# A change to a kernel

A Trainium2 kernel in raw Bass. Each change is traced through the code before it is run; then its result is given, and at the end why.

## The inputs

From the reference program:

~~~python
D_MODEL = 1024
BATCH = 1
SEQ = 256
DEPTH = 1
MOBA_HEADS = 8
HEAD_DIM = 64
MOBA_WIDTH = MOBA_HEADS * HEAD_DIM
MOBA_BLOCK = 256
MOBA_TOPK = 3
MOBA_Q_CHUNK = 32
ROPE_THETA = 500000.0
ROPE_DIM = HEAD_DIM // 4
RWKV_HEADS = 8
RWKV_WIDTH = RWKV_HEADS * HEAD_DIM
RWKV_DECAY_LORA = 64
RWKV_AAA_LORA = 64
RWKV_GATE_LORA = 128
RWKV_SHIFT_WIDTH = 3 * RWKV_WIDTH + RWKV_DECAY_LORA + RWKV_AAA_LORA + RWKV_GATE_LORA
GN_EPS = 64e-5
IN_SIZES = (MOBA_WIDTH, MOBA_WIDTH, MOBA_WIDTH, RWKV_SHIFT_WIDTH, 2 * D_MODEL)
IN_WIDTH = sum(IN_SIZES)
PEER_HEADS = 8
PEER_NKEYS = 128
PEER_EXPERTS = PEER_NKEYS * PEER_NKEYS
PEER_QDIM = 256
PEER_HALF = PEER_QDIM // 2
PEER_TOPK = 16
PEER_CHUNK = 128
RMS_EPS = 1e-6
NEG_INF = -1e30
NSA_HEADS = 8
NSA_KV_HEADS = 2
NSA_GROUP = NSA_HEADS // NSA_KV_HEADS
NSA_HEAD_DIM = 128
CMP_BLOCK = 32
CMP_STRIDE = 16
CMP_HIDDEN = 256
SEL_BLOCK = 64
SEL_TOPK = 16
WINDOW = 512
NSA_Q_BLOCK = 64
MLA_HEADS = 8
MLA_Q_RANK = 384
MLA_KV_RANK = 256
def setup_inputs(seed=0):
    out = dict(first_inputs(seed))
    for name, value in second_inputs(seed + 1).items():
        if name != "x":
            out[name + "_2"] = value
    return out
def setup_inputs(seed=0):
    import zlib
    import numpy as np
    out = dict(_drawn_inputs(seed))
    spreads = {}
    factors = {'b_ada': 3.548,
     'norm1_g': 5.045,
     'q_norm_g': 8.0,
     'k_norm_g': 8.0,
     'rwkv_w2': 6.459,
     'rwkv_k_k': 32.446,
     'rwkv_k_a': 4.026,
     'rwkv_ln_g': 22.42,
     'rwkv_ln_b': 58.282,
     'norm2_g': 3.846,
     'b_ada_2': 3.708,
     'attn_norm_2': 8.0,
     'ffn_norm_2': 14.9,
     'nsa_q_norm_2': 8.0,
     'nsa_kc_norm_2': 91.175,
     'nsa_ks_norm_2': 8.0,
     'nsa_kw_norm_2': 8.0,
     'cmp_k_pe_2': 5.174,
     'mla_cq_norm_2': 8.0,
     'mla_ckv_norm_2': 8.0,
     'mla_q_norm_2': 8.0,
     'mla_k_norm_2': 8.0,
     'b_conv_2': 33.562,
     'cmp_v_pe_2': 6.534}
    for name, (base, spread) in spreads.items():
        noise = np.random.default_rng([zlib.crc32(name.encode()), seed]).standard_normal(out[name].shape)
        drawn = base * np.exp(spread * noise) if base else spread * noise
        out[name] = __import__('jax').numpy.asarray(drawn.astype(out[name].dtype))
    for name, factor in factors.items():
        out[name] = (out[name] * factor).astype(out[name].dtype)
    return out
~~~

## The kernel

This version passes the check below. Parts that the changes do not touch are left out, as marked.

~~~python
from contextlib import ExitStack
import numpy as np
import concourse.bass as bass
from concourse import mybir
F32 = mybir.dt.float32
F32R = mybir.dt.float32r
BF16 = mybir.dt.bfloat16
I32 = mybir.dt.int32
U32 = mybir.dt.uint32
ALU = mybir.AluOpType
ACT = mybir.ActivationFunctionType
AX = mybir.AxisListType.X
# ... lines 13 to 18 left out
MH, MD = 8, 64
RN = 64
CH = 64
NCH = S // CH
PAIRS = 4
UN = PAIRS * NCH
# ... lines 25 to 34 left out
PHASES = [("w_in", 26), ("gates1", 16), ("proj", 8), ("w_out", 8), ("wq", 16), ("peer", 2 * NK),
# ... lines 36 to 43 left out
COUNT = dict(PHASES)
WIDTH = {"uq": 768, "uk": 512, "uv": 512}
COUNT.update(uk=4, uq=6, uv=4)
BESIDE = [("cmp_k", t) for t in range(8)] + [("cmp_v", t) for t in range(8)]
MIX = [tile for pair in zip([(name, t) for name in ("uk", "uq", "uv") for t in range(COUNT[name])], BESIDE)
       for tile in pair] + BESIDE[14:]
MIX_AT = {tile: FIRST["mix"] + i for i, tile in enumerate(MIX)}
RINGED = ["w_in", "gates1", "proj", "w_out", "wq", "w_in2", "uk", "uq", "uv", "late", "w_o"]
RING0 = {}
_n = 0
for _name in RINGED:
    RING0[_name] = _n
    _n += COUNT[_name]
SLOTS = 6
BANKS = 3
HSLOTS = 3
SPLIT = ["w_in", "gates1", "wq", "peer", "w_in2", "w_o", "ffn"]
# ... lines 61 to 64 left out
SKIP = {"w_in": 4, "gates1": GATE_SPLIT, "peer": EARLY}
# ... lines 66 to 81 left out
    COL[_name] = _n
    _n += _count
NCOL = _n
# ... lines 85 to 91 stand in the diff
          ("mla_cos", 256), ("mla_sin", 256), ("causal", 384), ("cmp_mask", TT * NCMP), ("cmp_valid", TT), ("fold", 30)]
def offsets(parts):
    at, n = {}, 0
# ... lines 95 to 98 left out
C1_AT, NC1 = offsets(CONST1)
S1_AT, NS1 = offsets(SELECT1)
C2_AT, NC2 = offsets(CONST2)
def shape_constants():
    p, f = np.arange(128)[:, None], np.arange(128)[None, :]
# ... lines 104 to 110 stand in the diff
    def rotation(width, half):
        r = np.zeros((128, 128))
        for base in range(0, 128, width):
            for i in range(half):
                r[base + half + i, base + i] = -1.0
                r[base + i, base + half + i] = 1.0
        return r
    row, lane = p % 32, np.arange(32)[None, :]
    sum_all = np.concatenate([np.tile(lane == r, (128, 1)) for r in range(4)], 1)
    sum_pair = np.concatenate([lane == 2 * r + p // 64 for r in range(2)], 1)
    sum_rope = np.concatenate([lane == p // 64, (lane < 2) & (p < 64)], 1)
# ... lines 122 to 128 stand in the diff
        inv = (np.float32(10000.0) ** (-np.arange(half, dtype=np.float32) * np.float32(2.0) / np.float32(width)))
        ang = np.arange(S, dtype=np.float32)[None, :] * inv.astype(np.float32)[:, None]
        ang = np.tile(ang, (128 // half, 1))
        return [np.cos(ang), np.where(p % width < half, 1.0, -1.0) * np.sin(ang)]
    t = np.arange(S).reshape(TT, 128).T[:, :, None]
    seen = (np.arange(NCMP) * CS + CB - 1)[None, None, :] <= t
    two = [-np.abs(rotation(64, 32)), sum_all, sum_rope, give_all,
           *table(128), *table(64), causal, np.where(seen, 0, NEG).reshape(128, -1), seen.any(-1),
           lane[:, :30] == row]
    cat = lambda parts: np.ascontiguousarray(np.concatenate([np.asarray(a, np.float32) for a in parts], 1))
    return cat(keep), cat(one), cat(two)
# ... lines 140 to 155 left out
def build_layer_pair(nc, a):
    with ExitStack() as ctx:
# ... lines 158 to 185 left out
        bank = [ctx.enter_context(nc.psum_tensor(f"bank{i}", [P, 512], F32)) for i in range(8)]
# ... lines 187 to 193 left out
        def over(ap, n):
            return ap.unsqueeze(1).to_broadcast([ap.shape[0], n, ap.shape[1]])
        r0, _ = region(arena, 0, [("zs", 3584), ("gates", 4096), ("g_rw", 1024), ("Pc", 1024), ("om", 1024),
                                  ("y", 1024), ("AR", 4096), ("G3", 4096), ("Tm", 1024), ("Xm", 1024), ("TTc", 1024),
                                  ("spare", 1024), ("BKV", 3072), ("state", 1024)])
        r0.update(region(arena, AFTER_WHI, [("const1", NC1)])[0])
        zs = r0["zs"].rearrange("p (m t) -> p m t", m=14)
        gates = r0["gates"].rearrange("p (m t) -> p m t", m=16)
        om = r0["om"].rearrange("p (m t) -> p m t", m=4)
        c1 = {n: r0["const1"][:, C1_AT[n]:C1_AT[n] + k] for n, k in CONST1}
        rA, _ = region(arena, 11776, [("qk", 2048), ("vtok", 1024), ("select1", NS1)])
        c1.update({n: rA["select1"][:, S1_AT[n]:S1_AT[n] + k] for n, k in SELECT1})
        rA.update(region(arena, 27136, [("crow", D), ("aring", ASLOTS * D), ("pos", 256)])[0])
# ... lines 207 to 219 left out
        Pc = r0["Pc"]
        g_rw = r0["g_rw"].rearrange("p (m t) -> p m t", m=4)
        yb = r0["y"]
        ARc = r0["AR"][:, 0:2048].rearrange("p (u k f) -> p u k f", u=UN, k=2)
        GL = r0["G3"].rearrange("p (u k f) -> p u k f", u=UN, k=4)
# ... lines 225 to 231 stand in the diff
        rP, _ = region(arena, 15872, [("yc", 1024), ("ysq", 1024), ("rt", 1024), ("rk", 1024), ("bon", 1024)])
        mix1 = r0["AR"][:, 0:2048].rearrange("p (m t) -> p m t", m=KT)
        mixt = r0["AR"][:, 2048:3072].rearrange("p (b k t) -> p b k t", b=2, k=2)
        rB, _ = region(arena, AFTER_WHI, [("crow", D)])
        rB.update(region(arena, 28160, [("aring", (BSLOTS - 1) * D)])[0])
        aringb = [rB["aring"][:, i * D:(i + 1) * D] for i in range(BSLOTS - 1)] + [r0["spare"]]
# ... lines 238 to 240 left out
        rG.update(region(arena, AFTER_WHI, [("ge", 768), ("crow2", D), ("iota", 128)])[0])
        rG.update(region(arena, AFTER_WHI + 768, [("away", 256), ("T3", 768)])[0])
        rG.update(region(arena, AFTER_WHI + 1920, [("ngate", 64)])[0])
        rG.update(region(arena, AFTER_WHI + 768, [("iotai", 128)])[0])
        spill = nc.dram_tensor("h_spill", [EARLY, P, S], F32, kind="Internal").ap()
        rG.update(region(xn_flat, 6 * S, [("half", AHALF)])[0])
# ... lines 247 to 297 left out
        att2.update(region(r2["XP"], 0, [("pt", 768), ("mx", 12), ("sm2", 24)])[0])
# ... lines 299 to 320 left out
        class Steps:
            def __init__(self, eng, s):
                self.eng, self.s, self.n = eng, s, 0
            def did(self, ins):
                ins.then_inc(self.s, 1)
                self.n += 1
                return self.n
            def settle(self):
                self.eng.wait_ge(self.s, self.n)
            def then(self, ins):
                self.did(ins)
                self.settle()
        def blocks(slot, k, width=128, at=0):
            return wring[:, slot, at + k * width:at + (k + 1) * width]
        def ring_tiles(pe, name, body, after=None):
            first, count, ring0 = FIRST[name], COUNT[name], RING0[name]
            def one(slot, bk, landing, ring_n):
# ... lines 338 to 340 left out
                body(slot, bank[bk]).then_inc(tile_done, 1)
            rounds = count // SLOTS if count >= 2 * SLOTS else 0
            n = 0
            if rounds and ring0 < BANKS:
                for u in range(SLOTS):
                    free = ring0 + u - BANKS + 1
                    one(slot_of(first + u), (ring0 + u) % BANKS, count_at(first + u), free if free > 0 else None)
                n, rounds = SLOTS, rounds - 1
            if rounds:
                with pe.Fori(0, rounds) as i:
                    for u in range(SLOTS):
                        t = first + n + u
                        one(slot_of(t), (ring0 + n + u) % BANKS, 16 * i + count_at(t),
                            SLOTS * i + (ring0 + n + u - BANKS + 1))
                n += rounds * SLOTS
            for k in range(n, count):
                one(slot_of(first + k), (ring0 + k) % BANKS, count_at(first + k), ring0 + k - BANKS + 1)
                if after:
                    after(k)
        def ring_tiles_split(pe, name, k0=None, k1=None):
            first, ring0 = FIRST[name], RING0[name]
            k0 = SKIP.get(name, 0) if k0 is None else k0
            k1 = COUNT[name] if k1 is None else k1
            def one(k, i=0):
# ... lines 365 to 369 left out
            if rounds:
                with pe.Fori(0, rounds) as i:
                    for k in range(k0, k0 + SLOTS):
                        one(k, i)
            for k in range(k0 + rounds * SLOTS, k1):
                one(k)
        def act_hi_of(act, name, k):
            n = FIRST[name] + k
            if k < COUNT[name]:
                act_hi(act, n, count_at(n), n - HSLOTS + 1)
        def lo_phase(eng, name, k0=None, k1=None):
            k0 = SKIP.get(name, 0) if k0 is None else k0
            k1 = COUNT[name] if k1 is None else k1
# ... lines 383 to 395 left out
        split_tiles = [FIRST[name] + k for name in SPLIT for k in range(SPLIT2 if name == "w_in2" else COUNT[name])
                       if k >= SKIP.get(name, 0) or (name == "peer" and k < EARLY_SPLIT and k != EARLY_PLAIN)]
        nth_split = {n: i + 1 for i, n in enumerate(split_tiles)}
        def act_hi(act, n, landing, used):
# ... lines 400 to 402 left out
            act.copy(whi[:, n % HSLOTS, :], wring[:, n % SLOTS, :]).then_inc(hi_ready, 1)
# ... lines 404 to 427 left out
        def matmul8_tokens(pe, bk, slot, norm=None, width=128):
            for b in range(TT):
                for k in range(KT):
                    if norm is not None and b == 0:
                        pe.wait_ge(xn_ready, KT * norm + k + 1)
                    mm = pe.matmul(bk[:, b * width:(b + 1) * width], xn[:, k, b * 128:(b + 1) * 128],
# ... lines 434 to 486 left out
        def x_upper(act, n, k):
            act.wait_ge(xn_ready, KT * n + k + 1)
            act.copy(xhi[:, k, :], xn[:, k, :]).then_inc(x_hi, 1)
# ... lines 490 to 587 left out
        def att_pe(pe, jobs, beside=None, between=None):
            def scores(j):
                n, bk = j["n"], score_bank(j)
# ... lines 591 to 597 left out
            def turn(j):
# ... lines 599 to 603 left out
                bk = turn_bank(j)
# ... lines 605 to 626 left out
        def att_act(act, jobs, beside=None):
# ... lines 628 to 638 left out
            def copy(j):
                n, buf = j["n"], j["buf"]
                act.wait_ge(a_turn, n + 1)
                if n >= 2:
                    act.wait_ge(a_out, n - 1)
                o = (n % 2) * 384
                if j["kind"] == "causal":
                    ins = act.copy(buf["pt"][:, o:o + 384], turn_bank(j)[:, 0:384])
                else:
                    ins = act.copy(buf["pt"][0:NCMP, o:o + 256], turn_bank(j)[0:NCMP, 0:256])
                ins.then_inc(a_pt, 1)
            turns(jobs, (2, exps), (0, copy), beside=beside)
        mix_ready, mix_hi, mix_lo = sem("mix_ready"), sem("mix_hi"), sem("mix_lo")
        def act_mix_upper(act, h):
            act.wait_ge(mix_ready, h + 1)
            act.copy(xhi[:, h, :], oA[:, h, :]).then_inc(mix_hi, 1)
# ... lines 655 to 660 left out
        def att_dve(dve, v, jobs, beside=None, outputs_first=False):
# ... lines 662 to 684 left out
            def output(j):
                if j["last"]:
                    dve.wait_ge(a_out, j["n"] + 1)
                    if j["weight"] is None:
                        dve.tensor_copy(j["out"], value_bank(j)[j["rows"], 0:S]).then_inc(a_free, 1)
# ... lines 690 to 707 left out
        all_rows, lo, hi = slice(0, 128), slice(0, 64), slice(64, 128)
        kz = rM["kz"].rearrange("p (h t) -> p h t", h=MH)
        qr = rM["qn"].rearrange("p (m t) -> p m t", m=8)
        moba_jobs = [dict(n=h, group=h, banks=MOBA_BANKS, first=True, last=True, kind="causal", scale=MD ** -0.5, gate=None, weight=None,
                          q=[qr[:, h // 2, :]], k=[kz[:, h, :]], M=128, buf=att1,
                          v=lambda b, h=h: vtok[:, b, (h // 2) * 128:(h // 2) * 128 + 128],
                          rows=(lo, hi)[h % 2], out=om[(lo, hi)[h % 2], h // 2, :], masks=dict(causal=c1["causal"]))
# ... lines 715 to 723 left out
            def tile(t):
                sp.dma_start(wring[:, t, :], a["w"][t]).then_inc(landed[t], 16)
# ... lines 726 to 740 left out
        def sp_w_in(sp):
            def tile(t):
                sp.wait_ge(tile_done, t - SLOTS + 1)
                sp.dma_start(wring[:, t % SLOTS, :], a["w"][t]).then_inc(landed[t % SLOTS], 16)
# ... lines 745 to 747 left out
            sp.dma_start(r0["const1"], a["const1"][:, 0:NC1]).then_inc(c1_loaded, 16)
# ... lines 749 to 760 left out
        def sp_layer1_out(sp):
# ... lines 762 to 765 left out
            sp.wait_ge(t_new, 10)
# ... lines 767 to 774 left out
        def sp_weights(sp, name, skip=0):
            first, count, w = FIRST[name] + skip, COUNT[name] - skip, WIDTH.get(name, D)
            def one(slot, n, freed, w=w):
# ... lines 778 to 792 left out
            def tile(n, i=0):
                sp.wait_ge(tile_done, SLOTS * i + (n - SLOTS + 1))
                sp.dma_start(wring[:, n % SLOTS, :], a["w"][SLOTS * i + n]).then_inc(landed[n % SLOTS], 16)
# ... lines 796 to 899 left out
        def act_w_in_tile(act, t):
            act_hi_of(act, "w_in", t + 2)
            tile_wait(act, "w_in", t)
            bk = bank[t % BANKS]
# ... lines 904 to 908 left out
        def act_w_in(act):
# ... lines 910 to 912 left out
            for b in range(TT):
                act.copy(vtok[:, b, :], bank[5 + b][:, :]).then_inc(ring_free, 2)
# ... lines 915 to 919 left out
            att_act(act, moba_jobs, beside=lambda t: t + ATT_TILE < COUNT["w_in"] and act_w_in_tile(act, t + ATT_TILE))
# ... lines 921 to 926 left out
        def dve_shift_start(dve, v):
            v.did(dve.memset(zraw[:, :, 0:1], 0.0))
        def dve_shift(dve, v, m):
            dve.wait_ge(ring_free, 12 + m + 1)
            v.then(dve.tensor_tensor(zs[:, m, :], zraw[:, m, 0:S], zraw[:, m, 1:S + 1], ALU.subtract))
            v.did(dve.scalar_tensor_tensor(zs[:, m, :], zs[:, m, :], col("rwkv_mu", m), zraw[:, m, 1:S + 1],
                                           ALU.mult, ALU.add))
        def dve_trig_turns(dve, v):
# ... lines 935 to 938 left out
            v.did(dve.tensor_scalar(kf, kf, 12582912.0, None, ALU.subtract))
        def dve_trig_angle(dve, v):
# ... lines 941 to 950 left out
            v.did(dve.tensor_scalar(ang, ang, float(np.float32(3.1415925)), -float(np.float32(3.1415925)),
# ... lines 952 to 964 left out
        def dve_w_in(dve, v):
# ... lines 966 to 972 left out
            def beside(t):
                if t + ATT_TILE + 1 < COUNT["w_in"]:
# ... lines 975 to 1019 left out
        def dve_moba_turned(dve, v):
            dve.wait_ge(mb_qn, 4)
            dve.wait_ge(trig, 1)
            v.then(dve.tensor_tensor(mt1.rearrange("p (m t) -> p m t", m=8), qr[:, :, :], over(rM["cos"], 8), ALU.mult))
            dve.wait_ge(head_rot, 1)
            for g in range(4):
                ins = dve.tensor_tensor(msq.rearrange("p (m t) -> p m t", m=8)[:, 2 * g:2 * g + 2, :],
                                        bank[3 + g][:, :].rearrange("p (m t) -> p m t", m=2), over(rM["sin"], 2),
# ... lines 1028 to 1031 left out
            for h, r in enumerate((lo, hi)):
                dve.tensor_tensor(kz[r, h::2, :], mt1[r, 1024:2048].rearrange("p (m t) -> p m t", m=4),
                                  msq[r, 1024:2048].rearrange("p (m t) -> p m t", m=4), ALU.add).then_inc(mb_q, 1)
        def pe_moba_sums(pe):
            pe.wait_ge(head_sq, 2)
            pe.wait_ge(c1_loaded, 32)
            for r in range(2):
                for g in range(4):
                    mm = pe.matmul(bank[3][32 * g:32 * g + 32, 0:S], c1["sum_pair"][:, 32 * r:32 * r + 32],
                                   msq[:, (2 * g + r) * S:(2 * g + r + 1) * S], start=(r == 0), stop=(r == 1))
            mm.then_inc(head_ss, 1)
        def pe_moba_give(pe):
            pe.wait_ge(head_inv, 1)
            for g in range(4):
                for r in range(2):
                    mm = pe.matmul(bank[3 + g][:, r * S:(r + 1) * S],
                                   c1["give_pair"][32 * g:32 * g + 32, 128 * r:128 * r + 128],
                                   mrt[32 * g:32 * g + 32, 0:S], start=True, stop=True)
                mm.then_inc(head_given, 1)
        def pe_moba_turn(pe):
            pe.wait_ge(mb_qn, 4)
            for g in range(4):
                mm = pe.matmul(bank[3 + g][:, :], c1["rot_moba"], mqn[:, 512 * g:512 * g + 512], start=True, stop=True)
            mm.then_inc(head_rot, 1)
        def act_moba_roots(act):
            act.wait_ge(head_ss, 1)
            act.activation(mrt[:, 0:S], bank[3][:, 0:S], ACT.Sqrt, scale=1.0 / MD, bias=col("eps")).then_inc(head_rt, 1)
            act_trig(act)
        def pe_gates1(pe, n0, n1):
            for n in range(n0, n1):
                t, k = divmod(n, KT)
                tile, r = FIRST["gates1"] + t, RING0["gates1"] + t
                if k == 0:
                    pe.wait_ge(landed[tile % SLOTS], count_at(tile))
                    pe.wait_ge(ring_free, r - BANKS + 1)
                if t >= GATE_SPLIT:
                    if k == 0:
                        pe.wait_ge(lo_ready, nth_split[tile])
                    mm = three(pe, bank[r % BANKS][:, 0:S], tile, k, xhi[:, k, :], xlo[:, k, :], k == 0, k == KT - 1)
                else:
                    mm = pe.matmul(bank[r % BANKS][:, 0:S], blocks(tile % SLOTS, k), xn[:, k, :],
                                   start=(k == 0), stop=(k == KT - 1))
                if k == KT - 1:
                    mm.then_inc(tile_done, 1)
        def act_gate_hi(act, t):
            if GATE_SPLIT <= t < COUNT["gates1"]:
                n = FIRST["gates1"] + t
                act_hi(act, n, count_at(n), None)
        def act_gates1(act, t0, t1):
            for t in range(t0, t1):
                tile_wait(act, "gates1", t)
                act.activation(gates[:, t, :], ring_bank("gates1", t)[:, 0:S], ACT.Sigmoid).then_inc(ring_free, 1)
# ... lines 1084 to 1086 left out
        bd_clear, bd_ready, u_ready, u_masked, u_copied = (sem("bd_clear"), sem("bd_ready"), sem("u_ready"),
                                                           sem("u_masked"), sem("u_copied"))
        t_init, t_x, t_xm = sem("t_init"), sem("t_x"), sem("t_xm")
        t_inc, t_added, tt_inc, t_new = sem("t_inc"), sem("t_added"), sem("tt_inc"), sem("t_new")
# ... lines 1091 to 1093 left out
        lora_wt = r0["AR"][:, 0:1536].rearrange("p (k f) -> p k f", k=3)
        four = lambda ap: ap.rearrange("p (m t) -> p m t", m=4)
        sixteen = lambda ap: ap.rearrange("p (u t) -> p u t", u=UN)
# ... lines 1097 to 1099 left out
        def pool_rwkv(pool):
# ... lines 1101 to 1103 left out
            pool.memset(sixteen(rR["rmask"])[:, :, 0:1], 0.0).then_inc(bd_clear, 1)
        quarters = lambda bk: bk[:, 0:256].rearrange("p (q f) -> p q f", q=PAIRS)
        def act_rwkv(act):
            act.wait_ge(a_free, MH)
            act.activation(lora_in_t[0:64, 0, :], zs[0:64, 12, :], ACT.Tanh)
            act.copy(lora_in_t[64:128, 0, :], zs[64:128, 12, :])
            act.activation(lora_in_t[:, 1, :], zs[:, 13, :], ACT.Sigmoid).then_inc(lora_in, 1)
            act_gates1(act, 0, 1)
# ... lines 1112 to 1124 left out
            act.copy(r0["g_rw"][:, 0:512], bank[7][:, :])
            act.copy(r0["g_rw"][:, 512:1024], bank[3][:, :]).then_inc(lora_in, 1)
# ... lines 1127 to 1130 left out
            act_gates1(act, 1, 3)
            act_gates1(act, 3, 6)
            for p in range(UN // 2):
                act.wait_ge(u_ready, p + 1)
                act.copy(BKVc[:, 2 * p:2 * p + 2, :, :],
# ... lines 1136 to 1158 stand in the diff
            for m in range(4):
                ins = dve.tensor_scalar(four(kk)[:, m, :], zs[:, 4 + m, :], col("rwkv_k_k", m), None, ALU.mult)
            v.then(ins)
# ... lines 1162 to 1185 left out
            dve.scalar_tensor_tensor(ARc[:, :, 0, :], sixteen(rR["Pprev"]), -1.0, sixteen(kk), ALU.mult, ALU.mult)
            dve.tensor_tensor(BKc[:, 0], sixteen(kk), sixteen(t1), ALU.mult)
# ... lines 1188 to 1233 stand in the diff
                dve.wait_ge(q_sa, c + 1)
                dve.tensor_copy(sasb[:, :, :], quarters(bank[4])).then_inc(q_sas, 1)
# ... lines 1236 to 1255 left out
        def dve_rwkv_out(dve, v):
# ... lines 1257 to 1268 left out
            for g in range(2):
                ins = dve.tensor_tensor(rP["bon"][:, 512 * g:512 * g + 512], bank[5 + g][:, :],
                                        r0["zs"][:, 2048 + 512 * g:2048 + 512 * g + 512], ALU.mult)
# ... lines 1272 to 1276 left out
                ins = dve.tensor_scalar(four(rP["yc"])[:, m, :], four(rP["yc"])[:, m, :], col("rwkv_ln_g", m),
                                        col("rwkv_ln_b", m), ALU.mult, ALU.add)
# ... lines 1279 to 1285 stand in the diff
            pe.wait_ge(lora_in, 1)
            for m in range(4):
# ... lines 1288 to 1291 left out
            pe_gates1(pe, 8, 15)
            pe.wait_ge(lora_in, 3)
            pe.wait_ge(rw_sq, 1)
            for q in range(PAIRS):
                g, r = divmod(q, 2)
                mm = pe.matmul(bank[4][32 * g:32 * g + 32, 0:S], c1["sum_pair"][:, 32 * r:32 * r + 32],
# ... lines 1298 to 1304 left out
            pe_gates1(pe, 15, 31)
            pe.wait_ge(rw_inv, 1)
            for q in range(PAIRS):
                g, r = divmod(q, 2)
                mm = pe.matmul(bank[5 + g][:, r * S:(r + 1) * S],
                               c1["give_pair"][32 * g:32 * g + 32, 128 * r:128 * r + 128],
                               rR["rtk"][32 * g:32 * g + 32, 0:S], start=True, stop=True)
            mm.then_inc(rw_given, 1)
# ... lines 1313 to 1319 stand in the diff
                bk, bt = bank[3 + p % 2], bank[5 + p % 2]
                for i in range(2):
                    u = 2 * p + i
                    for k in range(2):
                        at = 256 * i + 128 * k
                        for r in (lo, hi):
                            pe.matmul(bk[r, at:at + 128], BKc[r, k, u, :],
                                      ARc[r, u, :, :].rearrange("p k f -> p (k f)"), start=True, stop=True)
                    for k in range(3):
                        at = 192 * i + 64 * k
                        for h, r in enumerate((lo, hi)):
# ... lines 1331 to 1377 stand in the diff
                old = st[:, c % 2]
# ... lines 1379 to 1387 stand in the diff
                    if c:
                        for r in (lo, hi):
                            pe.matmul(quarter(bank[3], q, r), ARc[r, u, 0, :], old[r, q, :], start=True, stop=False)
                    for r in (lo, hi):
                        mm = pe.matmul(quarter(bank[3], q, r), G3c[r, u, 1, :], BKVc[r, u, 2, :], start=(c == 0), stop=True)
# ... lines 1393 to 1398 stand in the diff
                pe_gates1(pe, at + 1, at + 2)
                pe.wait_ge(q_sas, c + 1)
                if c + 1 < NCH:
                    for q in range(PAIRS):
                        u = us[q]
                        for r in (lo, hi):
                            pe.matmul(quarter(bank[5], q, r), BKVc[r, u, 0, :], sasb[r, q, :], start=True, stop=False)
                        for r in (lo, hi):
# ... lines 1407 to 1410 left out
                for q in range(PAIRS):
                    u, out = us[q], bank[6 + c % 2]
                    if c:
                        for r in (lo, hi):
                            pe.matmul(quarter(out, q, r), old[r, q, :], ARc[r, u, 1, :], start=True, stop=False)
                    for r in (lo, hi):
                        pe.matmul(quarter(out, q, r), sasb[r, q, :], G3c[r, u, 0, :], start=(c == 0), stop=False)
                    for r in (lo, hi):
                        mm = pe.matmul(quarter(out, q, r), BKVc[r, u, 2, :], G3c[r, u, 2, :], start=False, stop=True)
                mm.then_inc(q_y, 1)
                pe_gates1(pe, at + 2, at + 4)
            AT_END = AT_CHUNKS + 4 * NCH
# ... lines 1423 to 1430 left out
            pe_gates1(pe, AT_END, AT_END + 3)
# ... lines 1432 to 1435 left out
            pe_gates1(pe, AT_END + 3, 128)
        def act_rwkv_out(act):
            act.wait_ge(gn_ss, 2)
            for g in range(2):
                ins = act.activation(rP["rt"][:, 512 * g:512 * g + 512], bank[3 + g][:, :], ACT.Sqrt, scale=1.0 / RN,
                                     bias=col("gn_eps"))
# ... lines 1442 to 1448 stand in the diff
            y4, first, ring0 = four(yb), FIRST["proj"], RING0["proj"]
            def part(m, half):
                slot, bk = slot_of(first + m), bank[(ring0 + m) % BANKS]
# ... lines 1452 to 1454 left out
                for k in range(4):
                    mm = pe.matmul(bk[:, half * S:(half + 1) * S], blocks(slot, 4 * half + k), (om, y4)[half][:, k, :],
# ... lines 1457 to 1484 left out
        raw_add1 = r0["state"][:, 256:256 + RAW1]
# ... lines 1486 to 1491 left out
        def pe_w_out(pe):
            pe.wait_ge(ring_free, RING0["w_out"])
            ring_tiles(pe, "w_out", lambda slot, bk: matmul8(pe, bk[:, 0:S], slot, mix1),
# ... lines 1495 to 1505 left out
        def dve_residual(dve, name, vec, beside=None):
# ... lines 1507 to 1513 left out
            dve.wait_ge(ring_free, RING0[name] + COUNT[name])
# ... lines 1515 to 1524 left out
        def pe_route(pe):
# ... lines 1526 to 1536 left out
            pe.wait_ge(ring_free, RING0["wq"] + COUNT["wq"])
# ... lines 1538 to 1548 left out
        def act_route(act):
            act_subk(act)
            act.wait_ge(ada_used, 6 * KT)
            def leave(t):
# ... lines 1553 to 1559 left out
                else:
                    act.copy(qp[:, t, :], ring_bank("wq", t)[:, 0:S]).then_inc(ring_free, 1)
# ... lines 1562 to 1564 left out
            for t in range(COUNT["wq"]):
# ... lines 1566 to 1569 left out
            leave(COUNT["wq"] - 1)
            act_hi_early(act, 1)
            for n in range(NR // 4):
# ... lines 1573 to 1577 left out
                act.copy(sc[:, 4 * n:4 * n + 4, :], bank[3 + n % 4][:, :].rearrange("p (r n) -> p r n", r=4))\
# ... lines 1579 to 1584 left out
            act.copy(rank1, wide(baf[:, 1, :], PK)).then_inc(rank_wide, 1)
# ... lines 1586 to 1627 left out
        def top16(dve, v, rows):
            for values, _, row, _ in rows:
                v.did(dve.max(values[:, 0:8], row))
            v.settle()
            for values, index, row, scratch in rows:
                v.did(dve.max_index(index[:, 0:8], values[:, 0:8], row))
                v.did(dve.match_replace(scratch, values[:, 0:8], row, -3e38))
            v.settle()
            for values, _, _, scratch in rows:
                v.did(dve.max(values[:, 8:16], scratch))
            v.settle()
            for values, index, _, scratch in rows:
                v.did(dve.max_index(index[:, 8:16], values[:, 8:16], scratch))
        def dve_route(dve, v):
# ... lines 1642 to 1646 left out
            v.did(dve.tensor_copy(keys.rearrange("p r h x -> p (r h x)"), rK["ti"].bitcast(U32)))
# ... lines 1648 to 1658 left out
            v.did(dve.tensor_scalar(ba[:, 0, :], rK["bi"].bitcast(U32), 4, None, ALU.logical_shift_right))
# ... lines 1660 to 1662 left out
            v.did(dve.tensor_copy(iota16, rG["iota"][:, 0:PK]))
# ... lines 1664 to 1670 left out
            v.did(dve.tensor_tensor(hit[0], hit[0], key[0], ALU.mult))
# ... lines 1672 to 1674 left out
            both = hits.rearrange("p h q x -> p (h q) x")
# ... lines 1676 to 1821 left out
        def act_peer(act):
            def hi(n, i=0):
                if n < P0 + COUNT["peer"]:
                    act_hi(act, n, 16 * i + count_at(n), 6 * i + (n - HSLOTS + 1) if n >= P0 + HSLOTS else None)
            def weigh(j, i=0):
# ... lines 1827 to 1829 left out
                act.copy(Whi[:, j % 3, :], ge[:, j % 3, :]).then_inc(w_hi, 1)
            def turn(j, i=0, free=True):
# ... lines 1832 to 1835 left out
                act.copy(ge[:, j % 3, :], bank[j % 3][:, S:2 * S]).then_inc(h_rest, 1)
# ... lines 1837 to 1864 left out
            act.wait_ge(tile_done, P0 + COUNT["peer"])
            act.copy(tok[:, 1, 512:1024], tok_accs[1][1][:, :]).then_inc(tok_ready, 1)
# ... lines 1867 to 1874 left out
        def dve_peer(dve, v):
# ... lines 1876 to 1934 left out
            dve.wait_ge(tile_done, FIRST["peer"] + COUNT["peer"])
# ... lines 1936 to 1983 left out
        def act_w_in2(act):
            def leave(k):
                tile_wait(act, "w_in2", k)
                bk = ring_bank("w_in2", k)
# ... lines 1988 to 2097 left out
        def dve_compressed_values(dve, v):
            dve.wait_ge(ring_free, RING0["w_in2"] + COUNT["w_in2"])
# ... lines 2100 to 2170 left out
        def act_compress_copy(act, i):
# ... lines 2172 to 2174 left out
            act.copy(r2["hid"][:, :], bank[6 + i][:, 0:256]).then_inc(cm_hs, 1)
# ... lines 2176 to 2276 left out
        def pe_mla(pe):
# ... lines 2278 to 2346 left out
            pe.wait_ge(ring_free, RING0["uv"] + COUNT["uv"])
# ... lines 2348 to 2496 left out
        def act_ffn(act):
            def hi(n, i):
# ... lines 2499 to 2514 left out
            def upper(f, i):
# ... lines 2516 to 2518 left out
                act.copy(Whi[:, f % 2, :], Wf[:, f % 2, :]).then_inc(f_upper, 1)
# ... lines 2520 to 2787 left out
    put("gates1", column_tiles(w_in[:, 3328:]))
# ... lines 2789 to 2824 left out
def pack_columns(x):
# ... lines 2826 to 2829 left out
    inv64[:MD // 4] = np.tile(inv, 2)
# ... lines 2831 to 2840 left out
    return np.ascontiguousarray(np.concatenate([part[n].astype(np.float32) for n, _ in COLS], 1))
# ... lines 2842 to 2869 left out
~~~

## The check

Each version is built for the chip and then run in the instruction-level simulator with its race detector on. The run must end, and the outputs must be finite and agree with the reference within bounds. A version can fail by a data race, a semaphore race, a deadlock, NaN or inf, wrong values, a read of memory that it has not written, or a refusal by the build. The simulator fills memory that was never written with NaN and refuses most reads of bytes that still belong to an earlier tile.

## Change 1, to the kernel above

~~~diff
--- before.py
+++ after.py
@@ -85,7 +85,7 @@
 KEEP = [("ident", 128), ("ones", 128), ("blk64", 128)]
 KEEP_AT = {n: 128 * i for i, (n, _) in enumerate(KEEP)}
 NKEEP = 384
-CONST1 = [("g_mask", 256), ("mL", 6 * 64), ("mT1", 64), ("id64", 64), ("causal", 384), ("rot_moba", 128)]
+CONST1 = [("g_mask", 256), ("mL", 5 * 32), ("mT1", 32), ("id32", 32), ("causal", 384), ("rot_moba", 128)]
 SELECT1 = [("sum_pair", 64), ("give_pair", 256)]
 CONST2 = [("rot_mla", 128), ("sum_all", 128), ("sum_rope", 64), ("give_all", 512),
           ("nsa_cos", 256), ("nsa_sin", 256),
@@ -104,7 +104,7 @@
     same = (p // 64) == (f // 64)
     keep = [np.eye(128), np.ones((128, 128)), same]
     strict, incl = same & (p < f), same & (p <= f)
-    level = [(p // (2 * b) == f // (2 * b)) & (p // b % 2 == 1) & (f // b % 2 == 0) for b in (1, 2, 4, 8, 16, 32)]
+    level = [(p // (2 * b) == f // (2 * b)) & (p // b % 2 == 1) & (f // b % 2 == 0) for b in (1, 2, 4, 8, 16)]
     q = np.arange(128)[:, None]
     causal = np.concatenate([np.where(np.arange(128)[None] <= q, 0, NEG),
                              np.where(np.arange(256)[None] <= q + 128, 0, NEG)], 1)
@@ -122,7 +122,8 @@
     give_all = np.concatenate([np.tile(row == r, (1, 128)) for r in range(4)], 1)
     give_pair = np.concatenate([row == 2 * r + f // 64 for r in range(2)], 1)
     both = lambda m: np.tile(m[:64, :64], (2, 1))
-    one = [*(both(m) for m in (strict, incl, strict, incl)), *(both(m) for m in level), both(level[0].T), both(np.eye(128)), causal, rotation(MD, MD // 8),
+    fourfold = lambda m: np.tile(m[:32, :32], (4, 1))
+    one = [*(both(m) for m in (strict, incl, strict, incl)), *(fourfold(m) for m in level), fourfold(level[0].T), fourfold(np.eye(128)), causal, rotation(MD, MD // 8),
            sum_pair, give_pair]
     def table(width):
         half = width // 2
@@ -225,7 +226,11 @@
         LT, G3c = GL[:, :, 0, :], GL[:, :, 1:4, :]
         BKVc = r0["BKV"].rearrange("p (u k f) -> p u k f", u=UN, k=3)
         BKc = r0["AR"][:, 2048:4096].rearrange("p (k u f) -> p k u f", k=2, u=UN)
-        Tm, Xm, TTc = (r0[name].rearrange("p (u f) -> p u f", u=UN) for name in ("Tm", "Xm", "TTc"))
+        TTc = r0["TTc"].rearrange("p (u f) -> p u f", u=UN)
+        Tm, Xm, TTm = (ap.rearrange("p (u f) -> p u f", u=UN) for ap in
+                       (r0["Tm"][:, 0:512], r0["Xm"][:, 0:512], r0["Xm"][:, 512:1024]))
+        tile32 = lambda r, b: slice(64 * r + 32 * b, 64 * r + 32 * b + 32)
+        TILES32 = [(r, b) for r in range(2) for b in range(2)]
         st = r0["state"][:, 0:512].rearrange("p (b q f) -> p b q f", b=2, q=PAIRS)
         usb = r0["state"][:, 512:768].rearrange("p (q f) -> p q f", q=PAIRS)
         sasb = r0["state"][:, 768:1024].rearrange("p (q f) -> p q f", q=PAIRS)
@@ -1136,23 +1141,27 @@
                          bank[5 + p % 2][:, 0:384].rearrange("p (i k f) -> p i k f", i=2, k=3)).then_inc(u_copied, 1)
                 if p % 2:
                     act_gate_hi(act, GATE_SPLIT + p // 2 if p < 6 else COUNT["gates1"])
-            act_gates1(act, 6, 8)
+            act_gates1(act, 6, 7)
+            act.wait_ge(t_new, 8)
+            act.wait_ge(t_x, 11)
+            act.copy(Xm[tile32(1, 1)], sixteen(bank[4][tile32(1, 1), 0:512])).then_inc(t_xm, 1)
+            for r, b in TILES32:
+                act.copy(TTc[tile32(r, b), :, 32 * b:32 * b + 32], TTm[tile32(r, b)]).then_inc(t_new, 1)
+            act_gates1(act, 7, 8)
             act_gate_hi(act, 10)
-            act_gates1(act, 8, 9)
-            act.wait_ge(t_new, 10)
             act.dma_start(rB["crow"], a["crow"][0:1, :].to_broadcast([P, D])).then_inc(crow_loaded, 16)
             for c in range(NCH):
                 act.wait_ge(q_u, c + 1)
                 act.copy(usb[:, :, :], quarters(bank[3])).then_inc(q_us, 1)
                 if c == 2:
-                    act_gates1(act, 9, 10)
+                    act_gates1(act, 8, 9)
                 act.wait_ge(q_y, c + 1)
                 yv = yb.rearrange("p (q c t) -> p q c t", q=PAIRS, c=NCH)
                 act.copy(yv[:, :, c, :], quarters(bank[6 + c % 2])).then_inc(q_yc, 1)
-                if c in (0, 2):
-                    act_gate_hi(act, 11 + c // 2)
-            act_gates1(act, 10, 11)
-            act_gate_hi(act, 13)
+                if c == 2:
+                    act_gate_hi(act, 11)
+            act_gates1(act, 9, 10)
+            act_gate_hi(act, 12)
         def dve_rwkv(dve, v):
             lw, cum, cml, av, kk, t1 = (rR[n] for n in ("lw", "cum", "cml", "av", "kk", "t1"))
             zk = zs[:, 4:8, :]
@@ -1188,46 +1197,56 @@
             dve.tensor_tensor(ARc[:, :, 1, :], sixteen(Pc), sixteen(r0["zs"][:, 0:1024]), ALU.mult)
             ins = dve.tensor_tensor(BKc[:, 1], sixteen(r0["zs"][:, 1024:2048]), sixteen(rR["Pinv"]), ALU.mult)
             ins.then_inc(bd_ready, 1)
-            level = lambda k: c1["mL"][:, 64 * k:64 * k + 64]
-            eight = lambda bk: bk[:, :].rearrange("p (u f) -> p u f", u=8)
+            level = lambda k: c1["mL"][:, 32 * k:32 * k + 32]
+            eight = lambda ap: ap.rearrange("p (u f) -> p u f", u=8)
             g_mask = c1["g_mask"].rearrange("p (k f) -> p k f", k=4).unsqueeze(1).to_broadcast([P, 2, 4, 64])
+            dve.wait_ge(t_x, 1)
+            v.then(dve.tensor_tensor(Tm, sixteen(bank[7][:, :]), over(level(0), UN), ALU.mult))
+            dve.tensor_tensor(Tm, Tm, over(c1["id32"], UN), ALU.add).then_inc(t_init, 1)
+            for r in range(2):
+                dve.memset(TTc[tile32(r, 1), :, 0:32], 0.0)
             for p in range(UN // 2):
                 dve.wait_ge(u_ready, p + 1)
                 dve.tensor_tensor(GL[:, 2 * p:2 * p + 2, :, :],
                                   bank[3 + p % 2][:, :].rearrange("p (i k f) -> p i k f", i=2, k=4), g_mask,
                                   ALU.mult).then_inc(u_masked, 1)
-            dve.wait_ge(u_masked, UN // 2)
-            for h in range(2):
-                s = slice(8 * h, 8 * h + 8)
-                dve.wait_ge(t_x, h + 1)
-                v.did(dve.tensor_tensor(Tm[:, s, :], eight(bank[(7, 3)[h]]), over(level(0), 8), ALU.mult))
-                v.then(dve.tensor_tensor(TTc[:, s, :], LT[:, s, :], over(c1["mT1"], 8), ALU.mult))
-                dve.tensor_tensor(Tm[:, s, :], Tm[:, s, :], over(c1["id64"], 8), ALU.add).then_inc(t_init, 1)
-                dve.tensor_tensor(TTc[:, s, :], TTc[:, s, :], over(c1["id64"], 8), ALU.add).then_inc(t_init, 1)
-            dve.wait_ge(t_init, 4)
+                if p == 2:
+                    dve.wait_ge(t_x, 2)
+                    v.then(dve.tensor_tensor(TTm, sixteen(bank[7][:, :]), over(c1["mT1"], UN), ALU.mult))
+                    dve.tensor_tensor(TTm, TTm, over(c1["id32"], UN), ALU.add).then_inc(t_init, 1)
+            dve.wait_ge(t_init, 2)
             def masked(n):
                 dve.wait_ge(t_x, 2 + n + 1)
                 s = slice(8 * (n % 2), 8 * (n % 2) + 8)
-                dve.tensor_tensor(Xm[:, s, :], eight(bank[4 - n % 2]), over(level(1 + n // 2), 8), ALU.mult).then_inc(t_xm, 1)
-            def update(n):
+                dve.tensor_tensor(Xm[:, s, :], eight(bank[4 - n % 2][:, 0:256]), over(level(1 + n // 2), 8),
+                                  ALU.mult).then_inc(t_xm, 1)
+            def add_inc(n):
+                s = slice(8 * (n % 2), 8 * (n % 2) + 8)
+                if n >= 2:
+                    dve.wait_ge(t_added, n - 1)
+                dve.wait_ge(t_inc, n + 1)
+                dve.tensor_tensor(Tm[:, s, :], Tm[:, s, :], eight(bank[4 - n % 2][:, 0:256]), ALU.add).then_inc(t_added, 1)
+            def add_tt_inc(n):
                 s = slice(8 * (n % 2), 8 * (n % 2) + 8)
                 if n >= 2:
                     dve.wait_ge(t_new, n - 1)
-                    dve.wait_ge(t_added, n - 1)
-                if n < 8:
-                    dve.wait_ge(t_inc, n + 1)
-                    dve.tensor_tensor(Tm[:, s, :], Tm[:, s, :], eight(bank[5]), ALU.add).then_inc(t_added, 1)
                 dve.wait_ge(tt_inc, n + 1)
-                dve.tensor_tensor(TTc[:, s, :], TTc[:, s, :], eight(bank[6 + n % 2]), ALU.add).then_inc(t_new, 1)
+                dve.tensor_tensor(TTm[:, s, :], TTm[:, s, :], eight(bank[6 + n % 2][:, 0:256]), ALU.add).then_inc(t_new, 1)
             masked(0)
             masked(1)
-            for n in range(0, 10, 2):
-                update(n)
-                update(n + 1)
-                if n + 2 < 10:
+            for n in range(0, 8, 2):
+                add_inc(n)
+                add_inc(n + 1)
+                add_tt_inc(n)
+                add_tt_inc(n + 1)
+                if n + 2 < 8:
                     masked(n + 2)
                     masked(n + 3)
-            dve.wait_ge(t_new, 10)
+            dve.wait_ge(t_x, 11)
+            dve.tensor_copy(Xm[tile32(0, 1)], sixteen(bank[4][tile32(0, 1), 0:512])).then_inc(t_xm, 1)
+            dve.wait_ge(tt_inc, 9)
+            for r in range(2):
+                dve.tensor_copy(TTc[tile32(r, 0), :, 32:64], sixteen(bank[6][tile32(r, 0), 0:512])).then_inc(t_new, 1)
             last = sixteen(Pc)[:, :, CH - 1:CH]
             for c in range(NCH):
                 old, new = st[:, c % 2], st[:, (c + 1) % 2]
@@ -1279,7 +1298,7 @@
             v.then(ins)
             v.then(dve.tensor_tensor(rP["yc"], rP["yc"], rP["bon"], ALU.add))
             dve.tensor_tensor(yb, rP["yc"], r0["g_rw"], ALU.mult).then_inc(rw_out, 1)
-        AT_UNITS, AT_PRODUCTS, AT_CHUNKS = 49, 61, 73
+        AT_UNITS, AT_PRODUCTS, AT_CHUNKS = 49, 53, 65
         def pe_rwkv(pe):
             pe_gates1(pe, 0, 8)
             pe.wait_ge(lora_loaded, 16)
@@ -1313,7 +1332,22 @@
             pe_gates1(pe, 31, AT_UNITS)
             vc = sixteen(r0["zs"][:, 2048:3072])
             pe.wait_ge(bd_ready, 1)
+            rows64 = (lo, hi)
+            for u in range(UN):
+                for r, b in TILES32:
+                    s = slice(32 * b, 32 * b + 32)
+                    mm = pe.matmul(bank[7][tile32(r, b), 32 * u:32 * u + 32], ARc[rows64[r], u, 0, s],
+                                   BKc[rows64[r], 0, u, s], start=True, stop=True)
+            mm.then_inc(t_x, 1)
             for p in range(UN // 2):
+                if p == 2:
+                    pe.wait_ge(t_init, 1)
+                    for u in range(UN):
+                        for r, b in TILES32:
+                            s = slice(32 * b, 32 * b + 32)
+                            mm = pe.matmul(bank[7][tile32(r, b), 32 * u:32 * u + 32], BKc[rows64[r], 0, u, s],
+                                           ARc[rows64[r], u, 0, s], start=True, stop=True)
+                    mm.then_inc(t_x, 1)
                 if p >= 2:
                     pe.wait_ge(u_masked, p - 1)
                     pe.wait_ge(u_copied, p - 1)
@@ -1331,47 +1365,55 @@
                             x = vc[r, u, :] if k == 2 else BKc[r, k, u, :]
                             mm = pe.matmul(bt[r, at:at + 64], x, ident[r, 64 * h:64 * h + 64], start=True, stop=True)
                 mm.then_inc(u_ready, 1)
-            for h in range(2):
-                if h:
-                    pe.wait_ge(u_masked, UN // 2 - 1)
-                bk = bank[(7, 3)[h]]
-                for i in range(8):
-                    u = 8 * h + i
-                    for r in (lo, hi):
-                        mm = pe.matmul(bk[r, 64 * i:64 * i + 64], ARc[r, u, 0, :], BKc[r, 0, u, :], start=True, stop=True)
-                mm.then_inc(t_x, 1)
-            def blocks64(bk, n, left, right):
+            def tiles(out, n, left, right):
                 for i in range(8):
                     u = 8 * (n % 2) + i
-                    for r in (lo, hi):
-                        mm = pe.matmul(bk[r, 64 * i:64 * i + 64], left[r, u, :], right[r, u, :], start=True, stop=True)
+                    for r, b in TILES32:
+                        rows = tile32(r, b)
+                        mm = pe.matmul(out[rows, 32 * i:32 * i + 32], left(u, r, b), right[rows, u, :],
+                                       start=True, stop=True)
                 return mm
             def product(n):
                 if n >= 2:
                     pe.wait_ge(t_added, n - 1)
-                blocks64(bank[4 - n % 2], n, LT, Tm).then_inc(t_x, 1)
-            def increments(n):
+                tiles(bank[4 - n % 2], n, lambda u, r, b: LT[tile32(r, b), u, 32 * b:32 * b + 32], Tm).then_inc(t_x, 1)
+            def increment(n):
                 pe.wait_ge(t_xm, n + 1)
                 if n >= 2:
                     pe.wait_ge(t_new, n - 1)
-                if n < 8:
-                    if n >= 1:
-                        pe.wait_ge(t_added, n)
-                    blocks64(bank[5], n, TTc, Xm).then_inc(t_inc, 1)
-                blocks64(bank[6 + n % 2], n, Xm, TTc).then_inc(tt_inc, 1)
+                tiles(bank[4 - n % 2], n, lambda u, r, b: TTm[tile32(r, b), u, :],
+                      Xm).then_inc(t_inc, 1)
+            def tt_increment(n):
+                tiles(bank[6 + n % 2], n, lambda u, r, b: Xm[tile32(r, b), u, :], TTm).then_inc(tt_inc, 1)
             pe_gates1(pe, AT_UNITS, AT_PRODUCTS)
             pe.wait_ge(u_masked, UN // 2)
             pe.wait_ge(u_copied, UN // 2)
-            pe.wait_ge(t_init, 4)
+            pe.wait_ge(t_init, 2)
             product(0)
             product(1)
-            for n in range(0, 10, 2):
-                increments(n)
-                increments(n + 1)
-                if n + 2 < 10:
+            for n in range(0, 8, 2):
+                increment(n)
+                increment(n + 1)
+                tt_increment(n)
+                tt_increment(n + 1)
+                if n + 2 < 8:
                     product(n + 2)
                     product(n + 3)
-                    pe_gates1(pe, AT_PRODUCTS + 2 * n // 2, AT_PRODUCTS + 2 * (n + 2) // 2)
+                    pe_gates1(pe, AT_PRODUCTS + n, AT_PRODUCTS + n + 2)
+            pe.wait_ge(t_added, 8)
+            for u in range(UN):
+                for r in range(2):
+                    mm = pe.matmul(bank[4][tile32(r, 1), 32 * u:32 * u + 32], LT[tile32(r, 0), u, 32:64],
+                                   Tm[tile32(r, 0), u, :], start=True, stop=True)
+            mm.then_inc(t_x, 1)
+            pe_gates1(pe, AT_PRODUCTS + 6, AT_PRODUCTS + 8)
+            pe.wait_ge(t_xm, 10)
+            pe.wait_ge(t_new, 8)
+            for u in range(UN):
+                for r in range(2):
+                    mm = pe.matmul(bank[6][tile32(r, 0), 32 * u:32 * u + 32], Xm[tile32(r, 1), u, :],
+                                   TTm[tile32(r, 1), u, :], start=True, stop=True)
+            mm.then_inc(tt_inc, 1)
             pe_gates1(pe, AT_PRODUCTS + 8, AT_CHUNKS)
             each = [(q, r) for q in range(PAIRS) for r in (lo, hi)]
             for c in range(NCH):
@@ -1379,9 +1421,7 @@
                 us = [NCH * q + c for q in range(PAIRS)]
                 at = AT_CHUNKS + 4 * c
                 quarter = lambda bk, q, r: bk[r, 64 * q:64 * q + 64]
-                if c == 0:
-                    pe.wait_ge(t_new, 10)
-                else:
+                if c:
                     pe.wait_ge(q_st, c)
                 for q in range(PAIRS):
                     u = us[q]
@@ -1393,6 +1433,8 @@
                 mm.then_inc(q_u, 1)
                 pe_gates1(pe, at, at + 1)
                 pe.wait_ge(q_us, c + 1)
+                if c == 0:
+                    pe.wait_ge(t_new, 14)
                 for q, r in each:
                     mm = pe.matmul(quarter(bank[4], q, r), TTc[r, us[q], :], usb[r, q, :], start=True, stop=True)
                 mm.then_inc(q_sa, 1)
@@ -1442,7 +1484,7 @@
             ins.then_inc(gn_rt, 1)
             act.wait_ge(crow_loaded, 32)
             act.activation(rB["crow"], rB["crow"], ACT.Silu).then_inc(crow_ready, 1)
-            for t in range(11, COUNT["gates1"]):
+            for t in range(10, COUNT["gates1"]):
                 act_gates1(act, t, t + 1)
                 act_gate_hi(act, t + HSLOTS)
         def pe_proj(pe):
~~~

### Trace

1. The diff, hunk by hunk.
 - `CONST1`, `level`, `fourfold`: 32-wide masks `mL` (five), `mT1`, `id32`.
 - Views: `Tm` and `Xm` are 512 columns each, `TTm` is the upper half of the Xm area, and `TTc` stays 16 x 64. `tile32` and `TILES32` are new.
 - `act_rwkv`: gate tiles shift by one. ACT waits `t_new` 8 and `t_x` 11, copies a quadrant of bank 4 to `Xm`, then makes four copies into `TTc`, each raising `t_new`.
 - `dve_rwkv`: early Tm/TTm set-up from bank 7, eight updates, and a final Xm quadrant and two TTc copies, also on `t_new`.
 - `pe_rwkv`: 32 x 32 products in banks 7, 3, 4 and 6, a final combine, and new `AT_*` constants.
 - Chunk 0 waits `t_new` 14 before its `TTc` product. `act_rwkv_out` starts at tile 10.

2. Do the constants agree? The columns are 256 + 160 + 32 + 32 + 384 + 128 = 992. `one` gives 4 x 64, five levels, one transpose and one identity, then causal and rotation: the same 992. `level(1 + n // 2)` for n = 0..7 uses indices 1..4, and level 0 starts Tm. Closed.

3. Is the algebra right? For diagonal blocks, X = L T is masked, `increment` gives T X, and `tt_increment` gives X^T T^T. At the end `LT[tile32(r, 0), u, 32:64]` is L21 transposed, so bank 4 holds L21 T11 on the b=1 rows. The next matmul gives (L21 T11)^T T22^T, which is the upper right block of the transposed inverse, written to `TTc[tile32(r, 0), :, 32:64]`. Both diagonals are copied and the lower left is memset to 0.0. Every byte of TTc has a writer, so there is no NaN and no wrong value here.

4. Are the new matmuls legal? The first ones have K=64 at partition 0 or 64 and M=32 at 0, 32, 64 or 96. The others have K=32 at a 32-aligned start. Row tiles r=0 and r=1 write quadrants {0,1} and {2,3}. The Trainium skill's "PSUM — Partial Sum Buffer" places the clash per bank and quadrant, so they are apart. Each product is one start/stop matmul, so cleared written-bits lose nothing.

5. Start-up counts. PE raises `t_x` to 1 from bank 7. DVE reads it with `v.then`, adds `id32`, and raises `t_init` to 1. PE at p=2 waits `t_init` 1, rewrites bank 7, and raises `t_x` to 2. DVE takes it after masking p=2 and raises `t_init` to 2. PE needs `u_masked` 1 at p=2, which DVE gave earlier. No cycle.

6. Loop trips. n=0: `product(0)` gives `t_x` 3 in bank 4, `masked(0)` waits 3, and `increment(0)` waits `t_xm` 1 and reuses bank 4. `add_inc(0)` waits `t_inc` 1.
 `product(2)` waits `t_added` 1, so bank 4 and Tm are ready. `masked(2)` follows `add_tt_inc(1)`, which waited `tt_inc` 2, so PE has finished with Xm.
 `increment(2)` waits `t_new` 1, so bank 6 and TTm are settled. n=7: `t_x` 10, `t_xm` 8, `tt_inc` 8, `t_new` 8. Same-engine updates wait `t_added` n-1 and `t_new` n-1. Closed.

7. Final combine. PE waits `t_added` 8, writes bank 4, and `t_x` becomes 11. DVE copies quadrant 1 while ACT copies quadrant 3, so the quadrants differ. ACT overwrites its Xm quadrant after `t_new` 8, which implies `tt_inc` 8. `t_xm` 10 needs both copies, since eight came before. PE writes bank 6 after `t_new` 8 and raises `tt_inc` to 9. Closed.

8. Gate tiles. PE positions: 49..53, 53..59 in the loop, 59..61, 61..65, chunks 65..81, then 81..84 and 84..128. Tile 6 ends at 55, before `t_x` 11, so `act_gates1(6, 7)` is met. Tile 7 ends at 63, after ACT's copies. Tile 8 ends at 71 in chunk 1, and ACT takes it in c == 2. Tile 9 ends at 79 after the last `q_y`.
 Tile 10 starts at 80 and needs tile 7 freed, which it is. The upper copies are 10 after tile 7, 11 after 8, 12 after 9, then 13 after 10, three slots apart. No deadlock.

9. Chunk 0. `q_u` no longer waits for `t_new`; it writes bank 3, last read by `add_inc(7)` and covered by `t_added` 8. G3c and BKVc are covered by `u_masked` 8 and `u_copied` 8. The TTc read waits `t_new` 14 = 8 + 4 (ACT) + 2 (DVE), so all writers are included.

10. Who else waits on `t_new`? The old total was 10 (updates n = 0..9), all raised by DVE, with waits of 10 in ACT, DVE, PE and SP. The diff drops or changes those in ACT, DVE and PE. `sp_layer1_out` still has `sp.wait_ge(t_new, 10)`, and no hunk touches it. The new total is 14, so does one fixed set of increments lead to 10?
 After DVE's eighth, ACT makes four unordered-with-DVE increments: `act.copy(TTc[tile32(r, b), :, 32 * b:32 * b + 32], ...).then_inc(t_new, 1)`. DVE makes two: `dve.tensor_copy(TTc[tile32(r, 0), :, 32:64], ...).then_inc(t_new, 1)`.

11. Does anything order them? DVE's two wait `tt_inc` 9. PE raises that after `t_xm` 10 and `t_new` 8. `t_xm` 10 includes ACT's Xm copy, which precedes ACT's four TTc copies, but nothing in the chain waits for any of those four.
 Increments 9 and 10 may therefore be two from ACT, one from each, or two from DVE. Typical timing favours ACT, but no wait enforces it. The count of 10 in the SP wait can be reached by different increments.

12. Could SP's writes also race? The old 10 meant the inversion was over. Masks in const1 are last read by `masked(7)`, before count 8, so a load over const1 would still be safe, as ACT's `crow` load is. SP's destinations after the wait are left out, so no data race can be claimed.

13. Weighing. The arithmetic, banks, PE waits and gate schedule close. The open place is the stale SP wait, whose count of 10 is now mid-way through increments from two engines that nothing orders with each other. It is independent of the data and of actual timing. A semaphore race is the forecast, with some chance that the detector accepts it.

Verdict before the run: it fails with a semaphore race (chance of passing: 22 in 100).

### Result

The version passed the check. It also gave the right result on a Trainium2 chip.

## Why change 1 passed

A near version deadlocked:

~~~text
DeadlockException: Deadlock detected!
simulate(): machine quiescent with 22 timeline(s) still parked — deadlock:
  core 0 I-11439: parked on SemWait { wait: SyncWait { sync_type: semaphore, id: 188, ant_name: Some("tt_inc"), wait_mode: sem_ge_imm, wait_value: Some(9), wait_reg: None }, receive_overhead_ns: 7 }
  core 0 I-13922: parked on SemWait { wait: SyncWait { sync_type: semaphore, id: 136, ant_name: Some("hi_ready"), wait_mode: sem_ge_imm, wait_value: Some(26), wait_reg: None }, receive_overhead_ns: 35 }
[cut]
~~~

From that version to this one:

~~~diff
--- before.py
+++ after.py
@@ -1142,7 +1142,5 @@
                 if p % 2:
                     act_gate_hi(act, GATE_SPLIT + p // 2 if p < 6 else COUNT["gates1"])
-            act_gates1(act, 6, 8)
-            act_gate_hi(act, 10)
-            act_gates1(act, 8, 9)
+            act_gates1(act, 6, 7)
             act.wait_ge(t_new, 8)
             act.wait_ge(t_x, 11)
@@ -1150,4 +1148,6 @@
             for r, b in TILES32:
                 act.copy(TTc[tile32(r, b), :, 32 * b:32 * b + 32], TTm[tile32(r, b)]).then_inc(t_new, 1)
+            act_gates1(act, 7, 8)
+            act_gate_hi(act, 10)
             act.dma_start(rB["crow"], a["crow"][0:1, :].to_broadcast([P, D])).then_inc(crow_loaded, 16)
             for c in range(NCH):
@@ -1155,12 +1155,12 @@
                 act.copy(usb[:, :, :], quarters(bank[3])).then_inc(q_us, 1)
                 if c == 2:
-                    act_gates1(act, 9, 10)
+                    act_gates1(act, 8, 9)
                 act.wait_ge(q_y, c + 1)
                 yv = yb.rearrange("p (q c t) -> p q c t", q=PAIRS, c=NCH)
                 act.copy(yv[:, :, c, :], quarters(bank[6 + c % 2])).then_inc(q_yc, 1)
-                if c in (0, 2):
-                    act_gate_hi(act, 11 + c // 2)
-            act_gates1(act, 10, 11)
-            act_gate_hi(act, 13)
+                if c == 2:
+                    act_gate_hi(act, 11)
+            act_gates1(act, 9, 10)
+            act_gate_hi(act, 12)
         def dve_rwkv(dve, v):
             lw, cum, cml, av, kk, t1 = (rR[n] for n in ("lw", "cum", "cml", "av", "kk", "t1"))
@@ -1485,5 +1485,5 @@
             act.wait_ge(crow_loaded, 32)
             act.activation(rB["crow"], rB["crow"], ACT.Silu).then_inc(crow_ready, 1)
-            for t in range(11, COUNT["gates1"]):
+            for t in range(10, COUNT["gates1"]):
                 act_gates1(act, t, t + 1)
                 act_gate_hi(act, t + HSLOTS)
~~~

The easiest break is a cycle between ACT and PE over gate tile 7. `pe_gates1` raises `tile_done` for tile 7 at position 63. Before `pe.wait_ge(t_xm, 10)`, PE has issued only positions up to 60 (`pe_gates1(pe, AT_PRODUCTS + 6, AT_PRODUCTS + 8)`, with `AT_PRODUCTS` 53). Position 63 comes in the next gate call, after the final matmuls.

ACT must therefore raise its share of `t_xm` before it waits for tile 7. Here it does: `act_gates1(act, 6, 7)` needs only position 55, which the n = 2 trip issues. The Xm copy follows, and `act_gates1(act, 7, 8)` comes after the TTc copies.

The near version ran `act_gates1(act, 6, 8)` and `act_gates1(act, 8, 9)` first. ACT then waited for tile 7, PE for `t_xm` 10, and DVE for the ninth `tt_inc`. The message shows that last one: I-11439 parked on `tt_inc` 9. The `hi_ready` 26 waiter is likely the lower-half work of a gate tile whose `act_gate_hi` stood behind the blocked ACT call.

The deciding rule is that each engine's instruction stream meets its waits in order, so a wait may not stand ahead of the increment that its own producer needs. The later tiles also fit: tile 8 ends at 71, in chunk 1, before ACT's call at c == 2, and tile 9 ends at 79, after the last `q_y`, where ACT waits for it only after its loop. The near version's `act_gates1(act, 9, 10)` at c == 2 held a second cycle behind the first: position 79 comes after PE's wait for `q_us` 4, which ACT raises only at c == 3. The same diff removes it.

The trace in hindsight. Steps 10 and 11 counted correctly: the count in SP's `sp.wait_ge(t_new, 10)` falls among four ACT and two DVE increments that no wait orders with each other. Step 13 then made that the verdict, without following SP's earlier `tile_done` waits.

The printed code shows what 10 guarantees. ACT's four follow `act.wait_ge(t_new, 8)`, and DVE's two follow its own eight updates in program order. So whichever two arrive, all eight updates are done, and `masked(7)` with them. Step 12 had most of this and did not carry it into the weighing. Why the race detector stayed silent is not shown by the result.

Step 8 was right and held the real risk: "Tile 7 ends at 63, after ACT's copies". It stopped short of saying that PE parks at `t_xm` 10 before position 63, which makes the order of those ACT lines essential. The passing version does have the wait named as a fault.

To carry over. When a change makes one engine supply an increment in the middle of interleaved work, compare the last position the consumer has issued at that wait with every position the supplier waits for first. When a fixed count falls among unordered increments, work out what the waiting engine's earlier waits already cover before ranking it as the failure.
